# A change to a kernel

A Trainium2 kernel in raw Bass. Each change is traced through the code before it is run; then its result is given, and at the end why.

## The inputs

From the reference program:

~~~python
D_MODEL = 1024
BATCH = 1
SEQ = 256
DEPTH = 1
DEC_BATCH = 1
DEC_SEQ = 256
PAST_LEN = 128
PLE_DIM = 256
EPS = 1e-6
CONV_K = 4
SSD_HEADS = 16
SSD_HEAD_DIM = 64
SSD_INNER = SSD_HEADS * SSD_HEAD_DIM
SSD_GROUPS = 4
SSD_STATE = 128
SSD_XBC = SSD_INNER + 2 * SSD_GROUPS * SSD_STATE
SSD_CHUNK = 128
GDN_HEADS = 8
GDN_HEAD_DIM = 128
GDN_INNER = GDN_HEADS * GDN_HEAD_DIM
GDN_CHUNK = 64
PEER_HEADS = 8
PEER_KEYS = 128
PEER_EXPERTS = PEER_KEYS * PEER_KEYS
PEER_QDIM = 256
PEER_TOPK = 16
PEER_BLOCK = 128
IN_SIZES = (SSD_INNER, SSD_XBC, 2 * SSD_HEADS, 3 * GDN_INNER, GDN_INNER, 2 * GDN_HEADS, 2 * GDN_HEADS, D_MODEL, D_MODEL)
IN_COLS = sum(IN_SIZES)
IN_SPLITS = tuple(int(s) for s in np.cumsum(IN_SIZES)[:-1])
kernel_name = 'hybrid_bissd_bigdn_peer_encoder'
~~~

The reference program's inputs, by name, type and shape:

~~~text
x_prompt: float32 [1, 256, 1024]
x_sample: float32 [1, 256, 1024]
p_prompt: float32 [1, 1, 256, 256]
p_sample: float32 [1, 1, 256, 256]
norm_mix: float32 [1, 1024]
w_in: float32 [1, 1024, 9280]
ssd_conv_w: float32 [1, 4, 2048]
ssd_conv_b: float32 [1, 2048]
ssd_a_log: float32 [1, 2, 16]
ssd_dt_bias: float32 [1, 2, 16]
ssd_d: float32 [1, 16]
ssd_norm: float32 [1, 1024]
w_ssd_out: float32 [1, 1024, 1024]
gdn_conv_w: float32 [1, 4, 3072]
gdn_a_log: float32 [1, 2, 8]
gdn_dt_bias: float32 [1, 2, 8]
gdn_norm: float32 [1, 128]
w_gdn_out: float32 [1, 1024, 1024]
w_out: float32 [1, 1024, 1024]
norm_ffn: float32 [1, 1024]
peer_query: float32 [1, 1024, 2048]
peer_keys: float32 [1, 8, 2, 128, 128]
expert_u: float32 [1, 16384, 1024]
expert_v: float32 [1, 16384, 1024]
norm_ple: float32 [1, 1024]
w_ple_gate: float32 [1, 1024, 1024]
w_ple_proj: float32 [1, 256, 1024]
norm_final: float32 [1024]
~~~

## The kernel

This version passes the check below. Parts that the changes do not touch are left out, as marked.

~~~python
import numpy as np
import concourse.bass as bass
from concourse import mybir
from concourse.alu_op_type import AluOpType as ALU
ACT = mybir.ActivationFunctionType
AX = mybir.AxisListType
F32 = mybir.dt.float32
F32R = mybir.dt.float32r
U32 = mybir.dt.uint32
P = 128
SEQS = 2
L = 256
# ... lines 13 to 22 left out
PEER_H, PEER_K, TOPK = 8, 128, 16
NHZ = 2 * PEER_H
HK = PEER_H * TOPK
# ... lines 26 to 28 left out
DENSE = 3
TD = DENSE * P
PICK = T // P - DENSE
# ... lines 32 to 53 left out
class Steps:
    def __init__(self, eng, sem):
        self.eng, self.sem, self.base, self.k, self.i, self.per = eng, sem, 0, 0, None, 0
# ... lines 57 to 63 left out
    def done(self, ins):
        self.k += 1
        ins.then_inc(self.sem, 1)
        self.eng.wait_ge(self.sem, self.value())
def hold(eng, m, sem, value):
    eng.wait_ge(sem, value)
    eng.sem_inc(m.held[eng.engine], 1)
class Region:
    def __init__(self, nc, start, end):
        self.nc, self.at, self.end = nc, start, end
    def take(self, name, shape, dt=F32):
        size = 4 * int(np.prod(shape[1:]))
        size += -size % 32
        assert self.at + size <= self.end, (name, self.at + size - self.end)
        t = self.nc.alloc_sbuf_tensor_at(f"{name}_sb", shape, dt, offset=self.at)
        self.at += size
        return t
# ... lines 81 to 85 left out
AT_XT, AT_OG, AT_CH, AT_WORK, AT_END = 57.25, 73.25, 89.25, 169.25, 222.5
# ... lines 87 to 91 left out
def build(nc, ins, outs):
# ... lines 93 to 95 left out
    def sem(name):
        m.sems.append(nc.alloc_semaphore(name=name))
        return m.sems[-1]
    def region(start, end):
        return Region(nc, base + int(start * KB), base + int(end * KB))
    m.sem, m.region = sem, region
# ... lines 102 to 107 left out
    rows_at = r.at
# ... lines 109 to 114 left out
    m.g_dense = nc.dram_tensor("g_dense", (PEER_K, P, TD), F32, kind="Internal").ap()
# ... lines 116 to 125 left out
        last = pe.matmul(out, al, bh, start=False, stop=k == n - 1)
# ... lines 127 to 136 left out
class NormT:
    def __init__(self, nc, m, region, tag, col):
        self.nc, self.m, self.col = nc, m, col
        self.xs = region.take(f"{tag}_scaled", [P, TT, D])
        (self.sq_done, self.ms_done, self.root_done, self.vec, self.scaled, self.turned, self.high_done, self.out_done) = (
            m.sem(f"{tag}_{x}") for x in ("squares_done", "mean_done", "root_done", "vector_steps", "scaled_done", "turned",
                                          "high_done", "low_done"))
    def act(self, act, ready=lambda tt: None, between=lambda: None):
        m = self.m
        for tt in range(TT):
            ready(tt)
            act.activation(self.xs[:, tt, :], m.h[:, tt, :], ACT.Square,
                           accum_out=m.stat[:, 0, tt:tt + 1]).then_inc(self.sq_done, 1)
# ... lines 150 to 156 left out
    def dve(self, dve):
        m, st = self.m, Steps(dve, self.vec)
        dve.wait_ge(self.sq_done, TT)
        dve.tensor_scalar(m.stat[:, 1, :], m.stat[:, 0, :], 1.0 / D, EPS, ALU.mult, ALU.add).then_inc(self.ms_done, 1)
        dve.wait_ge(self.root_done, 1)
        st.done(dve.reciprocal(m.stat[:, 0, :], m.stat[:, 2, :]))
        for tt in range(TT):
# ... lines 164 to 171 left out
        for tt in range(TT):
# ... lines 173 to 191 left out
def project_stage(nc, m):
    norm = NormT(nc, m, m.region(AT_CH, AT_WORK), "mix_norm", COL_MIX)
    const_in, x_in = m.sem("constants_loaded"), [m.sem(f"tokens{tt}_loaded") for tt in range(TT)]
# ... lines 195 to 206 left out
    w_in = [m.sem(f"w_slot{j}_loaded") for j in range(2)]
    ws_in, small_high, small_low = m.sem("w_small_loaded"), m.sem("w_small_high"), m.sem("w_small_low")
    high, low = m.sem("w_high_done"), m.sem("w_low_done")
    prod, taps0, conv = m.sem("channels_product"), m.sem("centre_tap"), m.sem("other_taps")
    act_s, dve_s, act_small, dve_small = (m.sem(x) for x in ("conv_act_steps", "conv_dve_steps", "small_act", "small_dve"))
    small_prod, small_out, gate_out = m.sem("small_product"), m.sem("small_copied"), m.sem("gdn_decay_products")
    small_staged, small_turned = m.sem("small_staged"), m.sem("small_turned")
# ... lines 214 to 216 left out
    with nc.Block() as block:
# ... lines 218 to 325 left out
        def _(dve):
# ... lines 327 to 335 left out
            st.done(dve.tensor_tensor(z, m.small[:, :, 0:48], bias, ALU.add))
# ... lines 337 to 339 left out
            st.done(dve.tensor_scalar(nz, e, 2.0, None, ALU.add))
# ... lines 341 to 345 left out
            for c in co[-2:0:-1]:
                st.done(dve.scalar_tensor_tensor(q, q, c, e, ALU.add, ALU.mult))
            st.done(dve.scalar_tensor_tensor(q, q, co[0], s, ALU.add, ALU.mult))
            st.done(dve.tensor_scalar(z, z, 0.0, None, ALU.max))
            st.done(dve.scalar_tensor_tensor(m.small[:, :, 0:48], q, 2.0, z, ALU.mult, ALU.add))
# ... lines 351 to 353 left out
            with dve.Fori(0, TRIPS) as i:
                st.loop(i, 2 * TILES)
                for t in range(TILES):
# ... lines 357 to 360 left out
                    for n, (k, lo, hi) in enumerate(((0, 2, 0), (1, 1, 0), (3, 0, 1))):
                        yy = y[:, :, lo:L - hi]
                        xx = x[:, :, 0:L - lo] if lo else x[:, :, hi:L]
                        op = dve.scalar_tensor_tensor(yy, xx, tap(c, k), yy, ALU.mult, ALU.add)
# ... lines 365 to 371 left out
CH_X, CH_B, CH_C, CH_Q, CH_K, CH_V = 0, 8, 12, 16, 24, 32
def turn_stage(nc, m):
# ... lines 374 to 382 left out
    squared, summed, rooted, inverted, spread = (m.sem(x) for x in ("qk_squared", "qk_summed", "qk_rooted", "qk_inverted", "qk_spread"))
    scaled, turned, copied_a, copied_v = (m.sem(x) for x in ("qk_scaled", "turned", "turned_copied_act", "turned_copied_dve"))
    made, zeroed = m.sem("selectors_made"), m.sem("strip_zeroed")
    order = [(CH_X, m.xt), (CH_V, m.vt), (CH_K, m.kt)]
    HALF = 2
    with nc.Block() as block:
# ... lines 389 to 395 left out
        def _(act):
            for k in range(NQK):
                if k >= SLOTS:
                    act.wait_ge(summed, k - SLOTS + 1)
                act.activation(s2[:, k % SLOTS, :], m.ch[:, CH_Q + k, :], ACT.Square).then_inc(squared, 1)
            act.wait_ge(summed, NQK)
# ... lines 402 to 408 left out
        def _(pe):
            pe.wait_ge(made, 1)
            for k in range(NQK):
                pe.wait_ge(squared, k + 1)
                pe.matmul(m.ps[0:NQK, 0, :], strip[:, NQK - 1 - k:2 * NQK - 1 - k], s2[:, k % SLOTS, :], start=k == 0,
                          stop=k == NQK - 1).then_inc(summed, 1)
# ... lines 415 to 453 left out
def ssd_stage(nc, m):
# ... lines 455 to 457 left out
    sems = lambda name: [m.sem(f"ssd_{name}{s}") for s in range(SEQS)]
# ... lines 459 to 463 left out
    split_high, split_low = m.sem("decay_high"), m.sem("decay_low")
    sc, xd = per("masked_scores", [P, 2, 3, P]), per("x_dt", [P, 2, TS, SSD_R, SSD_P])
    staged, scored, stepped, summed, decayed = (sems(x) for x in ("staged", "scored", "steps_made", "summed", "decayed"))
    mixed, x_done, y_done, out_done = (sems(x) for x in ("mixed", "x_dt_done", "y_done", "out_done"))
    dve_s = m.sem("ssd_dve_steps")
    bank = lambda s, n: m.ps[:, 4 * s + n, :]
    with nc.Block() as block:
        @block.scalar
        def _(act):
# ... lines 473 to 476 left out
            with act.Fori(0, SSD_G) as g:
# ... lines 478 to 480 left out
                for d in range(2):
                    for s in range(SEQS):
                        act.wait_ge(summed[s], g * 2 + (d + 2))
# ... lines 484 to 487 left out
        def _(pool):
            pool.wait_ge(split_high, 1)
            pool.wait_ge(split_low, 1)
            with pool.Fori(0, SSD_G) as g:
                for d in range(2):
                    mask = sq(m, "ge" if d else "le").unsqueeze(1).broadcast_to([P, SSD_R, P])
                    for s in range(SEQS):
                        hold(pool, m, summed[s], g * 2 + (d + 1))
# ... lines 496 to 501 left out
        def _(pe):
            for s in range(SEQS):
                pe.sem_inc(summed[s], 1)
                pe.sem_inc(y_done[s], 1)
            pe.wait_ge(split_high, 2)
            with pe.Fori(0, SSD_G) as g:
# ... lines 508 to 514 left out
                for d in range(2):
                    before = "lt" if d else "gt"
                    for s in range(SEQS):
# ... lines 518 to 526 left out
                        last.then_inc(summed[s], 1)
# ... lines 528 to 538 left out
        def _(dve):
# ... lines 540 to 545 left out
            with dve.Fori(0, SSD_G) as g:
# ... lines 547 to 570 left out
                for s in range(SEQS):
# ... lines 572 to 575 left out
                    dve.tensor_tensor(xs[s], y, xs[s], ALU.add).then_inc(out_done[s], 1)
            st.end(SSD_G)
def gdn_stage(nc, m):
# ... lines 579 to 584 left out
    spare = m.region(AT_CH + 2 * CH_B, AT_CH + 2 * CH_Q)
    work = m.region(AT_WORK, AT_END - 4.25)
    def per(name, shape):
        size = 4 * int(np.prod(shape[1:]))
        return [(spare if spare.at + size <= spare.end else work).take(f"gdn_{name}{u}", shape) for u in U]
    halves = work.take("gdn_halves", [P, NL, P])
    sems = lambda name: [m.sem(f"gdn_{name}{u}") for u in U]
    kq = per("kq", [P, 2, L])
    steps, e, at, qk = (per(x, [P, 4, P]) for x in ("steps", "decay", "a_t", "qk"))
# ... lines 594 to 597 left out
    second_part, st8 = [x[:, 2:4, :] for x in at], [x[:, 2:4, :] for x in at]
    z, oq = first_part, invs
    (staged, kq_done, stepped, summed, decayed, weighed, a_made, levelled, inv_done, turned, first_done, second_done, y_done, y_copied,
     masked, qk_copied, p_done, split_done, u_done, vn_done, kd_done, s_done, s_copied, ks_done, z_done, w_done, o_done, out_done) = (
        sems(x) for x in ("staged", "kq", "steps_made", "summed", "decayed", "weighed", "a_made", "levelled",
# ... lines 603 to 605 left out
    dve_s, halves_in = m.sem("gdn_dve_steps"), m.sem("gdn_halves_loaded")
    nought = work.take("nought", [P, TD])
    cleared, nought_made = m.sem("gate_cells_cleared"), m.sem("nought_made")
# ... lines 609 to 614 left out
    with nc.Block() as block:
# ... lines 616 to 624 left out
        def _(act):
            with act.Fori(0, TRIPS) as i:
# ... lines 627 to 633 left out
                for u in U:
                    act.wait_ge(summed[u], i + 2)
# ... lines 636 to 668 left out
        def _(pool):
            pool.memset(nought[:, :], 0.0).then_inc(nought_made, 1)
            pool.wait_ge(halves_in, 16)
            with pool.Fori(0, TRIPS) as i:
                for u in U:
                    hh, s = lanes[u]
                    hold(pool, m, summed[u], i + 1)
# ... lines 676 to 679 left out
                def level(u, b):
                    pool.tensor_tensor(am[u], both(at[u]), pair(sq(m, f"lvl{b}")), ALU.mult).then_inc(levelled[u], 1)
# ... lines 682 to 700 left out
        def _(dve):
# ... lines 702 to 705 left out
            with dve.Fori(0, TRIPS) as i:
                st.loop(i, len(lanes))
                beta = lambda u, it: m.small[:, TS * lanes[u][1] + it % 2, bass.ds(i * HEADS + (48 + lanes[u][0] + it // 2 * GDN_H), 1)]
                for u in U:
# ... lines 710 to 712 left out
                    for it in range(4):
                        last = dve.scalar_tensor_tensor(at[u][:, it, :], qk[u][:, it, :], beta(u, it), kk[:, it % 2, 0, :],
                                                        ALU.mult, ALU.mult)
                    st.done(last)
                    dve.tensor_tensor(both(at[u]), both(at[u]), at[u][:, 2:4, :], ALU.add).then_inc(a_made[u], 1)
# ... lines 718 to 720 left out
                for lv in range(NL):
# ... lines 722 to 724 left out
                    for u in U:
                        if u in DVE_LANES and lv < NL - 1:
                            dve.wait_ge(y_done[u], i * NL + (lv + 1))
                            dve.tensor_tensor(am[u], both(at[u]), pair(sq(m, f"lvl{LEVELS[lv + 1]}")), ALU.mult).then_inc(levelled[u], 1)
# ... lines 729 to 740 left out
                for u in U:
# ... lines 742 to 746 left out
                    for n, it in enumerate(second):
                        t, c = TS * s + it % 2, bass.ds(i * HEADS + (hh + n * GDN_H), 1)
                        ks = bank4(u, 0)
                        dve.scalar_tensor_tensor(z[u][:, n, :], ks[:, 2 * n, :], m.ned[:, n, t, c],
                                                 m.vt[:, t, bass.ds(i * (HEADS * P) + hh * P, P)], ALU.mult, ALU.add)
                        last = dve.tensor_scalar(oq[u][:, it % 2, :], ks[:, 2 * n + 1, :], m.edk[:, n, t, c], None, ALU.mult)
                    last.then_inc(z_done[u], 1)
                for u in U:
                    hh, s = lanes[u]
                    dve.wait_ge(o_done[u], i + 1)
                    dve.tensor_tensor(m.og[:, TS * s:TS * s + TS, bass.ds(i * (HEADS * P) + hh * P, P)], both(bank4(u, 0)),
                                      oq[u][:, :, :], ALU.add).then_inc(out_done[u], 1)
            st.end(TRIPS)
        @block.tensor
        def _(pe):
            for u in U:
                pe.sem_inc(summed[u], 1)
                pe.sem_inc(ks_done[u], 1)
            with pe.Fori(0, TRIPS) as i:
                for u in U:
# ... lines 767 to 776 left out
                    last.then_inc(summed[u], 1)
# ... lines 778 to 830 left out
class Stream:
    def __init__(self, m, raw, split, tag, chunks):
# ... lines 833 to 836 left out
        self.loaded = [m.sem(f"{tag}_slot{j}_loaded") for j in range(2)]
        self.high_done, self.low_done, self.used, self.prod = (m.sem(f"{tag}_{x}") for x in ("high", "low", "first_half_used", "products"))
# ... lines 839 to 886 left out
def merge_stage(nc, m):
# ... lines 888 to 905 left out
    (silu, gated, squared, reduced, meaned, rooted, dve_s, scaled, turned, t_high, t_out, sig, mixed, m_high, m_low, added) = (
        m.sem(f"merge_{x}") for x in ("silu", "z_multiplied", "squared", "reduced", "meaned", "rooted", "dve_steps", "scaled",
                                      "turned", "turned_high", "turned_low", "gate_sigmoid", "mixed", "merged_high",
                                      "merged_low", "added"))
    n_x = (m.nh, m.nl)
    FIRST = (4, 8)
    with nc.Block() as block:
# ... lines 913 to 919 left out
        def _(pe):
            for p in range(4):
                stream.pe(pe, p, 4 * (p % 2), lambda tt: p < 2 or pe.wait_ge(silu, 4 * (p - 2) + tt + 1), n_x, True)
            for a in range(2):
# ... lines 924 to 933 left out
                for n in range(2):
                    for gate in range(2):
                        p = FIRST[a] + 2 * n + gate
                        def free(f):
                            if n == 0:
                                pe.wait_ge(t_out, KT * a + 4 * gate + f + 1)
                            else:
                                pe.wait_ge(sig if gate else mixed, 4 * (2 * a) + f + 1)
                        turned_in = lambda kt: n or gate or pe.wait_ge(t_out, KT * a + kt + 1)
                        stream.pe(pe, p, 4 * gate, free, n_x if gate else (yh, yl), False, turned_in)
# ... lines 944 to 997 left out
        def _(dve):
            st = Steps(dve, dve_s)
            def reduce(a, first):
                for tt in range(TT):
                    dve.wait_ge(squared, first + tt + 1)
                    dve.tensor_reduce(ss[:, a, tt, 0:G[a]], sqs[:, tt % 2, :].rearrange("p (g c) -> p g c", g=G[a]),
                                      AX.X, ALU.add).then_inc(reduced, 1)
# ... lines 1005 to 1021 left out
            for a in range(2):
                last = dve.tensor_scalar(ss[:, a, :, 0:G[a]], ss[:, a, :, 0:G[a]], G[a] / D, EPS, ALU.mult, ALU.add)
# ... lines 1024 to 1028 left out
            for a in range(2):
# ... lines 1030 to 1036 left out
                for n in range(2):
                    for f in range(4):
# ... lines 1039 to 1042 left out
                        else:
                            st.done(dve.tensor_tensor(sg[:, f, :], m.ps[:, f, :], sg[:, f, :], ALU.mult))
                            dve.tensor_tensor(o, o, sg[:, f, :], ALU.add).then_inc(mixed, 1)
# ... lines 1046 to 1050 left out
            for n in range(2):
                for tt in range(TT):
                    dve.wait_ge(prod, 4 * (12 + n) + tt + 1)
                    v = m.h[:, tt, n * CW:(n + 1) * CW]
                    dve.tensor_tensor(v, v, m.ps[:, 4 * n + tt, :], ALU.add).then_inc(added, 1)
def expert_stages(nc, m):
    g_dense = m.g_dense
    a_dense = nc.dram_tensor("a_dense", (PEER_K, P, T), F32, kind="Internal").ap()
    m.scores = m.region(AT_SCORES, AT_SCORES + 32).take("key_scores", [P, TT, NHZ, PEER_K])
    sel = m.region(AT_SCORES, AT_SCORES + KB_SELECTED)
    m.v_row, m.a_at = sel.take("chosen_expert", [P, PICK, HK], U32), sel.take("chosen_gelu_at", [P, PICK, HK], U32)
    m.v_gate = sel.take("chosen_gate", [P, PICK, HK])
    down = DownLoads(nc, m, g_dense, a_dense)
    for stage, args in ((query_stage, ()), (up_stage, (g_dense, a_dense, down)), (down_stage, (down, a_dense))):
        stage(nc, m, *args)
        end_stage(nc, m)
def query_stage(nc, m):
    r = m.region(AT_SCORES + 32, AT_END)
    norm = NormT(nc, m, r, "ffn_norm", COL_FFN)
    qT = r.take("queries", [P, NHZ, T])
    keys = r.take("keys", [P, NHZ, PEER_K])
    q_out, scored, s_out, keys_in = (m.sem(f"query_{x}") for x in ("copied", "scored", "scores_out", "keys_in"))
    stream = Stream(m, r, r, "query", [m.ins["peer_query"][n] for n in range(4)])
    with nc.Block() as block:
        @block.sync
        def _(sp):
            sp.dma_start(keys[:, :, :], m.ins["peer_keys"].rearrange("p (a k) -> p a k", k=PEER_K)).then_inc(keys_in, 16)
            stream.sp(sp)
        @block.gpsimd
        def _(pool):
            stream.pool(pool)
        @block.tensor
        def _(pe):
            norm.pe(pe)
            normed = lambda k: pe.wait_ge(norm.out_done, k + 1)
            for p in range(4):
                def free(f):
                    if p < 2:
                        normed(4 * p + f)
                    else:
                        pe.wait_ge(q_out, 4 * (p - 2) + f + 1)
                stream.pe(pe, p, 4 * (p % 2), free, (m.nh, m.nl), False, lambda kt: p or normed(kt))
            pe.wait_ge(keys_in, 16)
            pe.wait_ge(q_out, NHZ)
            for g in range(4 * TT):
                if g >= 8:
                    pe.wait_ge(s_out, g - 7)
                for a in range(4):
                    hz = 4 * (g % 4) + a
                    last = pe.matmul(m.ps[:, g % 8, a * P:(a + 1) * P], qT[:, hz, (g // 4) * P:(g // 4 + 1) * P], keys[:, hz, :],
                                     start=True, stop=True)
                last.then_inc(scored, 1)
        @block.scalar
        def _(act):
            norm.act(act, between=lambda: (stream.high(act, 0), stream.high(act, 1)))
            def copies(p):
                for f in range(4):
                    g = 4 * p + f
                    act.wait_ge(stream.prod, g + 1)
                    act.activation(qT[:, g, :], m.ps[:, g % 8, :], ACT.Copy).then_inc(q_out, 1)
            for p in range(4):
                stream.act(act, p, lambda: copies(p))
        @block.vector
        def _(dve):
            norm.dve(dve)
            for g in range(4 * TT):
                dve.wait_ge(scored, g + 1)
                dve.tensor_copy(m.scores[:, g // 4, 4 * (g % 4):4 * (g % 4) + 4, :].rearrange("p a k -> p (a k)"),
                                m.ps[:, g % 8, :]).then_inc(s_out, 1)
def up_stage(nc, m, g_dense, a_dense, down):
    RING = 4
    BLOCKS = PEER_K // RING
    PACE = 4.2
    FIRST = 12
    PREFETCH_AT = 100
    r = m.region(AT_SCORES + 32, AT_END - KB_DOWN)
    take = lambda name, shape, dt=F32: r.take(f"up_{name}", shape, dt)
    u, uh, ul = take("u", [P, RING, KT, P]), take("u_high", [P, RING, KT, P], F32R), take("u_low", [P, RING, KT, P], F32R)
    av = take("gelu", [P, RING, T])
    spare = take("spare", [P, NHZ * PEER_K])
    top_v, top_i, top_f = take("top_v", [P, NHZ, TOPK]), take("top_i", [P, NHZ, TOPK], U32), take("top_f", [P, NHZ, TOPK])
# ... lines 1132 to 1141 stand in the diff
    cells = g_dense.rearrange("j i t -> (j i t)").unsqueeze(1)
    exp_at = []
    with nc.Block() as block:
        @block.vector
        def _(dve):
            st = Steps(dve, dve_s)
            split = [FIRST, -62.0]
            def low_part():
                j, n = split[0], split[0] % RING
                dve.wait_ge(high, j + 1)
                dve.tensor_tensor(ul[:, n, :, :], u[:, n, :, :], bits32(uh[:, n, :, :]), ALU.subtract).then_inc(low_dve, 1)
                split[0] += 1
            def spent(us):
                split[1] += us
                if split[1] >= PACE and split[0] < PEER_K:
                    split[1] -= PACE
                    low_part()
            def top16(values, rest, v, i, us):
                st.done(dve.max(v[:, 0:8], values))
                dve.max_index(i[:, 0:8], v[:, 0:8], values)
                st.done(dve.match_replace(rest, v[:, 0:8], values, NEG))
                st.done(dve.max(v[:, 8:16], rest))
                last = dve.max_index(i[:, 8:16], v[:, 8:16], rest)
                spent(us)
                return last
            flat = lambda x: x.rearrange("p h k -> p (h k)")
            heads = lambda x: x.rearrange("p (h k) -> p h k", k=TOPK)
            grid = lambda x: x.rearrange("p (h k a) -> p h k a", h=PEER_H, k=TOPK)
            iota = sq(m, "iota")
            st.done(dve.tensor_reduce(token[:, 0:1], sq(m, "gt"), AX.X, ALU.add))
            for tt in range(1, TT):
                dve.tensor_scalar(token[:, tt:tt + 1], token[:, 0:1], float(tt * P), None, ALU.add)
            for tt in range(TT):
                scores = m.scores[:, tt, :, :]
                cand = flat(scores)
                for hz in range(NHZ):
                    last = top16(scores[:, hz, :], spare[:, hz * PEER_K:(hz + 1) * PEER_K], top_v[:, hz, :], top_i[:, hz, :], 1.7)
                st.done(last)
                dve.tensor_copy(top_f[:, :, :], top_i[:, :, :])
                tv = top_v[:, :, :].rearrange("p (h z) k -> p h z k", z=2)
                st.done(dve.tensor_tensor(grid(cand), tv[:, :, 0, :].unsqueeze(3).broadcast_to([P, PEER_H, TOPK, TOPK]),
                                          tv[:, :, 1, :].unsqueeze(2).broadcast_to([P, PEER_H, TOPK, TOPK]), ALU.add))
                spent(2.6)
                for h in range(PEER_H):
                    c, rest = (x[:, h * TOPK * TOPK:(h + 1) * TOPK * TOPK] for x in (cand, spare))
# ... lines 1187 to 1193 stand in the diff
                    if z == 0:
                        st.done(dve.tensor_scalar(part[:, :], flat(pos[:, :, :]), 4, None, ALU.logical_shift_right))
                    else:
                        st.done(dve.tensor_scalar(part[:, :], flat(pos[:, :, :]), 15, None, ALU.bitwise_and))
                    st.done(dve.tensor_copy(part_f[:, :], part[:, :]))
                    eq = spare[:, :].rearrange("p (n a) -> p n a", a=TOPK)
                    st.done(dve.tensor_tensor(eq, part_f[:, :].unsqueeze(2).broadcast_to([P, HK, TOPK]),
                                              iota[:, 0:TOPK].unsqueeze(1).broadcast_to([P, HK, TOPK]), ALU.is_equal))
                    spent(2.8)
                    tf = top_f[:, :, :].rearrange("p (h z) k -> p h z k", z=2)[:, :, z, :].unsqueeze(2)
                    st.done(dve.tensor_tensor(grid(spare[:, :]), grid(spare[:, :]), tf.broadcast_to([P, PEER_H, TOPK, TOPK]), ALU.mult))
                    spent(3.3)
                    st.done(dve.tensor_reduce(chosen[:, z, :], eq, AX.X, ALU.add))
                    spent(2.3)
                first, second = chosen[:, 0, :], chosen[:, 1, :]
                dve.wait_ge(exped, tt + 1)
                st.done(dve.tensor_reduce(sums[:, :], gate, AX.X, ALU.add))
                st.done(dve.reciprocal(sums[:, :], sums[:, :]))
                st.done(dve.tensor_tensor(gate, gate, sums[:, :].unsqueeze(2).broadcast_to([P, PEER_H, TOPK]), ALU.mult))
                st.done(dve.scalar_tensor_tensor(at_f[:, :], second, float(P), first, ALU.mult, ALU.add))
# ... lines 1214 to 1220 stand in the diff
                    dve.tensor_copy(m.v_row[:, tt - DENSE, :], part_f[:, :])
                spent(2.0)
            for n in range(split[0], PEER_K):
                low_part()
        @block.sync
        def _(sp):
            def load(j):
                sp.dma_start(u[:, j % RING, :, :].rearrange("p k i -> p (k i)"), eu[j]).then_inc(u_in[j % RING], 16)
            for n in range(RING):
                sp.sem_inc(a_stored[n], 16)
                load(n)
            for j in range(PEER_K):
                if j + RING < PEER_K:
                    if j < FIRST:
                        sp.wait_ge(low_pool, j + 1)
                    else:
                        sp.wait_ge(low_dve, j - FIRST + 1)
                    load(j + RING)
                sp.wait_ge(gelu, j + RING + 1)
                sp.dma_start(a_dense[j], av[:, j % RING, :]).then_inc(a_stored[j % RING], 16)
                if j in range(PREFETCH_AT, PREFETCH_AT + 2 * DOWN_J):
# ... lines 1242 to 1248 stand in the diff
                for j in range(DOWN_J):
                    down.load_weights(sp, b, b, j)
        @block.gpsimd
        def _(pool):
            for j in range(FIRST):
                n = j % RING
# ... lines 1255 to 1267 stand in the diff
            def split(j):
                n = j % RING
                act.wait_ge(u_in[n], 16 * (j // RING + 1))
                act.activation(uh[:, n, :, :], u[:, n, :, :], ACT.Copy).then_inc(high, 1)
            for n in range(RING):
                split(n)
# ... lines 1274 to 1280 stand in the diff
                act.wait_ge(prod, j + 1)
                act.wait_ge(a_stored[n], 16 * (j // RING + 1))
                act.activation(av[:, n, :], m.ps[:, n, :], ACT.Gelu).then_inc(gelu, 1)
                if j + RING < PEER_K:
                    split(j + RING)
        @block.tensor
        def _(pe):
            def key(n, gelus):
                pe.wait_ge(gelu, gelus)
                products(pe, m.ps[:, n, :], [(uh[:, n, k, :], ul[:, n, k, :]) for k in range(KT)],
                         [(m.nh[:, k, :], m.nl[:, k, :]) for k in range(KT)]).then_inc(prod, 1)
            with pe.Fori(0, FIRST // RING) as i:
                for n in range(RING):
                    pe.wait_ge(low_pool, i * RING + (n + 1))
                    key(n, i * RING + (n + 1))
            with pe.Fori(0, BLOCKS - FIRST // RING) as i:
                for n in range(RING):
                    pe.wait_ge(low_dve, i * RING + (n + 1))
                    key(n, i * RING + (FIRST + n + 1))
class DownLoads:
    def __init__(self, nc, m, g_dense, a_dense):
        r = m.region(AT_END - KB_DOWN, AT_END)
        self.v = r.take("down_v", [P, 2, DOWN_J, D])
        self.a, self.g = (r.take(f"down_{x}", [P, 2, DOWN_J, TD]) for x in ("gelu", "gates"))
        self.v_in, self.a_in, self.g_in = ([nc.alloc_semaphore(name=f"down_{x}{b}_loaded") for b in range(2)] for x in "vag")
        self.ev = m.ins["expert_v"].rearrange("p (j n) -> p j n", n=D)
        self.ad, self.gd = (x.rearrange("j i t -> i j t") for x in (a_dense, g_dense))
    def load_v(self, sp, n, b, j):
        sp.dma_start(self.v[:, b, j:j + 1, :], self.ev[:, bass.ds(n * DOWN_J + j, 1), :]).then_inc(self.v_in[b], 16)
    def load_weights(self, sp, n, b, j):
        sp.dma_start(self.a[:, b, j:j + 1, :], self.ad[:, bass.ds(n * DOWN_J + j, 1), 0:TD]).then_inc(self.a_in[b], 16)
        sp.dma_start(self.g[:, b, j:j + 1, :], self.gd[:, bass.ds(n * DOWN_J + j, 1), :]).then_inc(self.g_in[b], 16)
def down_stage(nc, m, down, a_dense):
    JB = DOWN_J
    NB = PEER_K // JB
    BANKS = 2 * DENSE
    HALF = JB // 2
    r = m.region(AT_SCORES + KB_SELECTED, AT_END - KB_DOWN)
    take = lambda name, shape, dt=F32: r.take(f"down_{name}", shape, dt)
    v, a, g, v_in, a_in, g_in = down.v, down.a, down.g, down.v_in, down.a_in, down.g_in
    vh, vl = ([take(f"v{b}_{x}", [P, JB, D], F32R) for b in range(2)] for x in ("high", "low"))
    wh, wl = take("w_high", [P, 2, JB, TD], F32R), take("w_low", [P, 2, JB, TD], F32R)
    odd = take("odd_rows_sum", [P, PICK, D])
    picked, w4 = take("picked_gelu", [P, PICK, HK]), take("picked_weights", [P, 2, PICK, JB])
    sums = lambda u: (m.h[:, DENSE + u, :], odd[:, u, :])
    m.sems += v_in + a_in + g_in
    sem = lambda name: m.sem(f"down_{name}")
    prod, weighed, w_high, w_low, v_high, v_low_pool, v_low_dve, picked_w, taken, zeroed = (
        sem(x) for x in ("products", "weighed", "w_high_done", "w_low_done", "v_high_done", "v_low_pool", "v_low_dve",
                         "picked_weights_done", "rows_taken", "odd_zeroed"))
    row_in = [sem(f"row{s}_gathered") for s in range(ROW_SLOTS)]
    gelu_in = [sem(f"gelu{b}_gathered") for b in range(2)]
    gelus = a_dense.rearrange("j i t -> (j i t)").unsqueeze(1)
    experts = m.ins["expert_v"].rearrange("p (j n) -> (p j) n", n=D)
    with nc.Block() as block:
        @block.sync
        def _(sp):
            with sp.Fori(1, NB // 2) as i:
                for b in range(2):
                    sp.wait_ge(w_low, i * (2 * JB) + (b - 1) * JB)
                    for j in range(JB):
                        down.load_weights(sp, i * 2 + b, b, j)
                    sp.wait_ge(v_low_pool, i * (2 * HALF) + (b - 1) * HALF)
                    sp.wait_ge(v_low_dve, i * (2 * HALF) + (b - 1) * HALF)
                    for j in range(JB):
                        down.load_v(sp, i * 2 + b, b, j)
        @block.scalar
        def _(act):
            with act.Fori(0, NB // 2) as i:
                for b in range(2):
                    act.wait_ge(v_in[b], i * (16 * JB) + 16 * JB)
                    act.wait_ge(prod, i * 2 + (b + 1))
                    for j in range(JB):
                        act.activation(vh[b][:, j, :], v[:, b, j, :], ACT.Copy).then_inc(v_high, 1)
                    for j in range(JB):
                        act.wait_ge(weighed, i * (2 * JB) + (b * JB + j + 1))
                        act.activation(wh[:, b, j, :], a[:, b, j, :], ACT.Copy).then_inc(w_high, 1)
        @block.gpsimd
        def _(pool):
            def gather(n):
                for u in range(PICK):
                    for k in range(n * JB, (n + 1) * JB):
                        at = bass.IndirectOffsetOnAxis(ap=m.a_at[:, u, k:k + 1], axis=0)
                        pool.indirect_dma_start(picked[:, u, k:k + 1], None, gelus, at).then_inc(gelu_in[n % 2], 16)
                for u in range(PICK):
                    for q in range(JB):
# ... lines 1367 to 1370 left out
                        at = bass.IndirectOffsetOnAxis(ap=m.v_row[:, u, n * JB + q:n * JB + q + 1], axis=0)
                        pool.indirect_dma_start(m.rows[:, s, :], None, experts, at).then_inc(row_in[s], 16)
# ... lines 1373 to 1381 left out
        def _(dve):
# ... lines 1383 to 1397 left out
            def weights(i, b):
# ... lines 1399 to 1401 left out
                dve.tensor_tensor(w4[:, b, :, :], picked[:, :, k], m.v_gate[:, :, k], ALU.mult).then_inc(picked_w, 1)
            def rows(i, b):
                n = i * 2 + b
                dve.wait_ge(picked_w, n + 1)
                for u in range(PICK):
                    for q in range(JB):
# ... lines 1408 to 1410 left out
                        dve.scalar_tensor_tensor(out, m.rows[:, s, :], w4[:, b, u, q:q + 1], out, ALU.mult, ALU.add).then_inc(taken, 1)
# ... lines 1412 to 1429 left out
            dve.wait_ge(taken, HK * PICK + 2)
            dve.tensor_tensor(m.h[:, DENSE:TT, :], m.h[:, DENSE:TT, :], odd[:, :, :], ALU.add)
            dve.wait_ge(prod, NB + 2)
            for q in range(BANKS):
                half, tt = divmod(q, DENSE)
                o = m.h[:, tt, half * CW:(half + 1) * CW]
                dve.tensor_tensor(o, o, m.ps[:, q, :], ALU.add)
        @block.tensor
        def _(pe):
            pe.sem_inc(prod, 2)
            def tile(q):
                half, tt = divmod(q, DENSE)
# ... lines 1442 to 1471 left out
def output_stage(nc, m):
# ... lines 1473 to 1481 left out
    (g_out, gate, added, squared, meaned, rooted, dve_s, y_done, p_in, stored) = (
        m.sem(f"ple_{x}") for x in ("projected", "gate", "added", "squared", "meaned", "rooted", "dve_steps",
                                    "y_done", "p_loaded", "stored"))
    stream = Stream(m, r, r, "ple", [m.ins["w_ple_gate"][n] for n in range(2)])
    with nc.Block() as block:
        @block.sync
        def _(sp):
# ... lines 1489 to 1492 left out
            for tt in range(TT):
                sp.wait_ge(y_done, tt + 1)
                sp.dma_start(m.outs[tt // TS][0, (tt % TS) * P:(tt % TS + 1) * P, :], y[:, tt, :]).then_inc(stored, 16)
            sp.wait_ge(stored, 16 * TT)
# ... lines 1497 to 1500 left out
        def _(pe):
            norm.pe(pe)
            normed = lambda k: pe.wait_ge(norm.out_done, k + 1)
            for n in range(2):
# ... lines 1505 to 1507 left out
                for tt in range(TT):
                    if n:
                        pe.wait_ge(added, tt + 1)
# ... lines 1511 to 1513 left out
                if n:
                    stream.pe(pe, n, 0, lambda tt: pe.wait_ge(gate, tt + 1), (m.nh, m.nl), True)
        @block.scalar
        def _(act):
            norm.act(act, between=lambda: (stream.high(act, 0), stream.high(act, 1)))
            def gates(n):
                for tt in range(TT):
                    g = 4 * n + tt
                    act.wait_ge(stream.prod, g + 1)
                    if g >= 4:
                        act.wait_ge(added, g - 3)
                    act.activation(sg[:, g % 4, :], m.ps[:, g % 4, :], ACT.Sigmoid).then_inc(gate, 1)
            for n in range(2):
                stream.act(act, n, lambda: gates(n))
            for tt in range(TT):
                act.wait_ge(added, 4 + tt + 1)
                act.activation(y[:, tt, :], m.h[:, tt, :], ACT.Square, accum_out=fin[:, 0, tt:tt + 1]).then_inc(squared, 1)
# ... lines 1531 to 1533 left out
        def _(dve):
            norm.dve(dve)
            st = Steps(dve, dve_s)
            for g in range(8):
                n, tt = divmod(g, 4)
                dve.wait_ge(gate, g + 1)
# ... lines 1540 to 1542 left out
                dve.tensor_tensor(o, o, sg[:, tt, :], ALU.add).then_inc(added, 1)
            dve.wait_ge(squared, TT)
            dve.tensor_scalar(fin[:, 1, :], fin[:, 0, :], 1.0 / D, EPS, ALU.mult, ALU.add).then_inc(meaned, 1)
# ... lines 1546 to 1551 left out
def layouts(**a):
# ... lines 1553 to 1557 left out
    at = np.cumsum([0, 1024, 2048, 32, 3072, 1024, 16, 16, 1024, 1024])
    part = lambda n: w[:, at[n]:at[n + 1]]
    conv_w = np.concatenate([part(1), part(3)], axis=1)
    gates = np.concatenate([part(0), part(7), part(4), part(8)], axis=1)
# ... lines 1562 to 1572 left out
    d = {
# ... lines 1574 to 1578 left out
        "w_gates": chunk(gates),
# ... lines 1580 to 1600 left out
~~~

## The check

Each version is built for the chip and then run in the instruction-level simulator with its race detector on. The run must end, and the outputs must be finite and agree with the reference within bounds. A version can fail by a data race, a semaphore race, a deadlock, NaN or inf, wrong values, a read of memory that it has not written, or a refusal by the build. The simulator fills memory that was never written with NaN and refuses most reads of bytes that still belong to an earlier tile. The race detector takes semaphore waits and drains, with what follows from them, as order. Queue order serves between TensorE's matmuls and transposes, except in the row-tile case below; on another engine it does not order a compute instruction's write after an earlier compute instruction's read, whatever the distance. It also counts as data races, when nothing orders them, two engines on one PSUM bank and 32-partition quadrant, reads included; two matmuls from different row tiles of one tiling mode into one bank and quadrant; and two Pool instructions in which different Q7 cores both read or both write the same 16 partitions, the cores being counted from each operand's start partition. A wait on an engine's compute instruction covers its earlier compute instructions. Most reads of SBUF or PSUM bytes last written under another tensor's name are refused, padding included.

## Change 1, to the kernel above

~~~diff
--- before.py
+++ after.py
@@ -1132,10 +1132,11 @@
     best, pos, part = take("best", [P, PEER_H, TOPK]), take("pos", [P, PEER_H, TOPK], U32), take("part", [P, HK], U32)
     part_f, sums, token = take("part_f", [P, HK]), take("sums", [P, PEER_H]), take("token", [P, TT])
     chosen, at_f = take("chosen", [P, 2, HK]), take("place", [P, HK])
-    gates, place = take("gates", [P, DENSE, HK]), take("gate_at", [P, DENSE, HK], U32)
+    gates, place = take("gates", [P, HK]), take("gate_at", [P, DENSE, HK], U32)
+    summed = take("gates_summed", [P, DENSE, HK])
     sem = lambda name: m.sem(f"up_{name}")
     dve_s, exped, placed, maxed = (sem(x) for x in ("dve_steps", "gate_exp", "gates_placed", "best_less_max"))
-    added = [sem(f"gates_added{tt}") for tt in range(DENSE)]
+    stored = [sem(f"gates_stored{tt}") for tt in range(DENSE)]
     u_in, a_stored = [sem(f"u{n}_loaded") for n in range(RING)], [sem(f"gelu{n}_stored") for n in range(RING)]
     high, low_dve, low_pool, prod, gelu = sem("u_high_done"), sem("u_low_dve"), sem("u_low_pool"), sem("products"), sem("gelu_done")
     eu = m.ins["expert_u"]
@@ -1187,7 +1188,7 @@
                     last = top16(c, rest, best[:, h, :], pos[:, h, :], 2.4)
                 st.done(last)
                 top1 = best[:, :, 0:1].broadcast_to([P, PEER_H, TOPK])
-                gate = heads(gates[:, tt, :] if tt < DENSE else m.v_gate[:, tt - DENSE, :])
+                gate = heads(gates[:, :] if tt < DENSE else m.v_gate[:, tt - DENSE, :])
                 dve.tensor_tensor(gate, best[:, :, :], top1, ALU.subtract).then_inc(maxed, 1)
                 exp_at.append(split[0])
                 for z in range(2):
@@ -1214,7 +1215,14 @@
                 st.done(dve.scalar_tensor_tensor(at_f[:, :], at_f[:, :], float(TD if tt < DENSE else T),
                                                  token[:, tt:tt + 1].broadcast_to([P, HK]), ALU.mult, ALU.add))
                 if tt < DENSE:
-                    dve.tensor_copy(place[:, tt, :], at_f[:, :]).then_inc(placed, 1)
+                    dve.tensor_copy(place[:, tt, :], at_f[:, :])
+                    for k in range(HK):
+                        last = dve.scalar_tensor_tensor(spare[:, k % TOPK * HK:(k % TOPK + 1) * HK], at_f[:, :], at_f[:, k:k + 1], gates[:, :], ALU.is_equal, ALU.mult,
+                                                        accum_out=summed[:, tt, k:k + 1])
+                        if k % TOPK == TOPK - 1:
+                            last.then_inc(placed, 1)
+                            dve.wait_ge(placed, tt * PEER_H + k // TOPK + 1)
+                            spent(4.2)
                 else:
                     dve.tensor_copy(m.a_at[:, tt - DENSE, :], at_f[:, :])
                     st.done(dve.scalar_tensor_tensor(part_f[:, :], first, float(PEER_K), second, ALU.mult, ALU.add))
@@ -1242,7 +1250,7 @@
                     b, n = divmod(j - PREFETCH_AT, DOWN_J)
                     down.load_v(sp, b, b, n)
             for tt in range(DENSE):
-                sp.wait_ge(added[tt], 16 * HK)
+                sp.wait_ge(stored[tt], 16 * HK)
             for n in range(RING):
                 sp.wait_ge(a_stored[n], 16 * (BLOCKS + 1))
             for b in range(2):
@@ -1255,13 +1263,13 @@
                 pool.wait_ge(high, j + 1)
                 pool.tensor_tensor(ul[:, n, :, :], u[:, n, :, :], bits32(uh[:, n, :, :]), ALU.subtract).then_inc(low_pool, 1)
             for tt in range(DENSE):
-                pool.wait_ge(placed, tt + 1)
                 for h in range(PEER_H):
+                    pool.wait_ge(placed, tt * PEER_H + h + 1)
                     if h:
-                        pool.wait_ge(added[tt], 16 * TOPK * h)
+                        pool.wait_ge(stored[tt], 16 * TOPK * h)
                     for k in range(h * TOPK, (h + 1) * TOPK):
                         at = bass.IndirectOffsetOnAxis(ap=place[:, tt, k:k + 1], axis=0)
-                        pool.indirect_dma_start(cells, at, gates[:, tt, k:k + 1], None, compute_op=ALU.add).then_inc(added[tt], 16)
+                        pool.indirect_dma_start(cells, at, summed[:, tt, k:k + 1], None).then_inc(stored[tt], 16)
         @block.scalar
         def _(act):
             act.sem_inc(gelu, RING)
@@ -1274,7 +1282,7 @@
             for j in range(PEER_K):
                 for tt in range(TT):
                     if j == max(exp_at[tt] - RING + 1, 0):
-                        gate = gates[:, tt, :] if tt < DENSE else m.v_gate[:, tt - DENSE, :]
+                        gate = gates[:, :] if tt < DENSE else m.v_gate[:, tt - DENSE, :]
                         act.wait_ge(maxed, tt + 1)
                         act.activation(gate, gate, ACT.Exp).then_inc(exped, 1)
                 n = j % RING
~~~

### Trace

1. The hunks in order.
   - Allocation: `gates` shrinks from `[P, DENSE, HK]` to `[P, HK]`. `summed` `[P, DENSE, HK]` is new. The three `added` semaphores become three `stored`.
   - DVE: the gate view for a dense tile becomes `gates[:, :]`.
   - DVE: after `place[:, tt, :]` come 128 `scalar_tensor_tensor` per dense tile. They dump into `spare`, have `accum_out=summed[:, tt, k:k + 1]`, and increment `placed` once per 16. Each group has a self-wait and `spent(4.2)`.
   - SP: the final wait uses `stored[tt]`.
   - Pool: the `placed` wait moves inside `h`. The scatter source is `summed`, and `compute_op=ALU.add` is gone.
   - ACT: the Exp view for dense tiles is `gates[:, :]`.

2. Space. `gates` falls from 1536 to 512 bytes and `summed` adds 1536, so the net growth is 512 bytes per partition. The printed takes sum as follows:
   - u, uh and ul 49152; av 8192; spare 8192; top_* 3072;
   - best, pos and part 1536; part_f 512; sums 32; token 32;
   - chosen 1024; place in fp32 512; gates 512; gate_at 1536; summed 1536.

   The total is 75840 bytes. The bounds `AT_SCORES` and `KB_DOWN` are in omitted lines, so the slack cannot be formed. The growth is small.

3. Does `gates`, now shared by tiles, get overwritten early? In tile 0 DVE writes it with the subtract (`maxed` 1), and ACT runs Exp in place after `act.wait_ge(maxed, tt + 1)`. DVE waits `exped` 1, then reduces and multiplies with `st.done`. The 128 new instructions read it.
   - Tile 1's subtract is a DVE write after DVE reads, which queue order does not cover.
   - The k=127 instruction increments `placed` to 8, and DVE runs `dve.wait_ge(placed, 0*8 + 7 + 1)` = 8 before `spent`. A wait on an engine's compute instruction covers its earlier compute instructions, so all 128 reads are done.
   - For tile 1 the waits are 9 to 16, and for tile 2 they are 17 to 24.
   - ACT's access for tile 0 is covered by `exped` 1, and its access for tile 1 by `maxed` 2.

   The subtract to `gates` is ordered on both sides.

4. Are the operands of the new instruction ready? `at_f` is last written by an `st.done` instruction, so both the stream and the pointer scalar `at_f[:, k:k + 1]` are waited for. That matters because the Trainium skill's VectorE page says a `[P,1]` scalar written by the previous op is read stale without a semaphore. `gates` is also last written under `st.done`, ahead of the `at_f` steps. All operands are fp32 in SBUF, and the tile allocations start at partition 0, so the unlike-quadrant hang does not arise.

5. `spare` slots. k=0 writes columns 0..127, k=15 writes 1920..2047, and the width is NHZ*PEER_K = 2048, so the dump fits. k=16 reuses slot 0.
   - The wait after k=15 (`placed` 1) orders the write after write.
   - Before k=0, the last user of `spare` is `tensor_reduce(chosen[:, z, :], eq, ...)` under `st.done`.
   - After k=127 the wait precedes tile 1's `match_replace` into `spare`.

   Inside a group the 16 slots are disjoint. Each instruction writes its own `summed` column.

6. Does the arithmetic equal the former accumulate? `(at_f == at_f[k]) * gates`, summed over 128 columns, gives the total gate of every choice of this token with the same cell. `at_f` is (second*128 + first)*384 + token, at most 128*128*384 - 1 = 6291455, below 2^24, so equality is exact. Every duplicate cell then receives the same total, up to identical rounding since the column order is the same. This needs the accumulator to add and to start fresh per instruction. The skill's DVE pages describe an accumulator output but do not say which operation this form takes. With add the value is right; with a product it would be wrong. This remains a moderate doubt, and so does the builder's acceptance of `accum_out` here.

7. Pool reads. For tile tt and head h, Pool waits `placed` at tt*8+h+1. The first values are 1, 2 and 3; tile 1 head 3 gives 12; the last is 24. DVE increments after columns 16h..16h+15 are finished, exactly the columns of `range(h * TOPK, (h + 1) * TOPK)`.
   - The copy to `place[:, tt, :]` has no increment of its own. It is earlier on DVE than the k=15 instruction, whose increment covers it.
   - DVE writing columns 16.. while the DMAs read columns 0..15 touches different bytes.
   - `summed` and `place` have one row per tile, so no later tile overwrites a DMA source.

8. DRAM writes without add. Within one DMA, each partition is a different token, so the indices are unique, as the skill's DMA page demands for a scatter. Within one head the 16 choices are distinct candidates, hence distinct experts. Across heads the same cell may recur: h=1 waits `stored[0]` 16*16*1 = 256, which equals everything issued for h=0. h=7 waits 1792. Different tiles have tokens offset by 128, hence different cells. Experts chosen once or by several heads all end at the full total, whichever head stores last. Unchosen cells still rely on the earlier zeroing, whose lines are mostly omitted and untouched. The gather in the passing code uses the same call without `compute_op`, so a plain copy is expressible.

9. Semaphore counts. `placed` is raised only by DVE. Pool's and DVE's waits both name values of that single ordered stream. `stored[tt]` receives 128 DMAs × 16 = 2048, and SP waits `16 * HK` = 2048. Each intermediate Pool wait asks for the full count of what was issued on it, so no partial completions of a later DMA can satisfy it.

10. Can the extra `spent(4.2)` calls upset the schedule? One tile was worth 27.2 + 2.6 + 19.2 + 16.8 + 2.0 = 67.8, and four make 271.2. The dense tiles add 3*8*4.2 = 100.8. Less 62, this is 310, at 4.2 each about 73 low parts. `split[0]` therefore reaches about 85, below 128, and the closing loop does the rest.
    - `exp_at` shifts, but it is recorded by the DVE body before ACT's is traced. For `exp_at` = E, ACT runs Exp at j = E-3, having split keys 0..E.
    - DVE reached `maxed` after low parts only below E, so it needed `high` ≤ E, which was already given.
    - ACT's earlier iterations need products of keys ≤ E-4, whose low parts are done. With E=12, j=9.
    - After `maxed`, DVE's further low parts need more `high`, which ACT supplies once past the Exp.

    No cycle forms. Pool finishes its `FIRST` splits before its first `placed` wait, so PE's `low_pool` waits are not delayed.

11. Ring safety. A new low part writes `ul[:, n]` after `high` j+1. ACT issues that split only after gelu j-4, which follows `prod`, so PE has finished with the slot. The earlier calls to `low_part` do not bypass this wait.

12. Weighing. The riskiest new access is the reuse of `gates` and `spare` across tiles and groups, closed by `dve.wait_ge(placed, tt * PEER_H + k // TOPK + 1)`. The plain scatter of duplicate cells is closed by `pool.wait_ge(stored[tt], 16 * TOPK * h)` together with equal totals. What remains is the accumulator's operation in `scalar_tensor_tensor` and the unseen region bound. Neither shows a fault in the printed lines. The forecast is a pass.

Verdict before the run: it passes the check (chance of passing: 82 in 100).

### Result

The version passed the check. It also gave the right result on a Trainium2 chip.

## Why change 1 passed

A near version failed with a data race:

~~~text
RaceCondition: Single-core race (core 0)
WRITE(up_same_expert_sb_6680) without proper synchronization with prior op WRITE(up_same_expert_sb_6680) which is DVE instruction #1052, but this WRITE is only synchronized with DVE instructions through #1050.
[cut]
~~~

From that version to this one:

~~~diff
--- before.py
+++ after.py
@@ -1134,5 +1134,5 @@
     chosen, at_f = take("chosen", [P, 2, HK]), take("place", [P, HK])
     gates, place = take("gates", [P, HK]), take("gate_at", [P, DENSE, HK], U32)
-    same, summed = take("same_expert", [P, HK]), take("gates_summed", [P, DENSE, HK])
+    summed = take("gates_summed", [P, DENSE, HK])
     sem = lambda name: m.sem(f"up_{name}")
     dve_s, exped, placed, maxed = (sem(x) for x in ("dve_steps", "gate_exp", "gates_placed", "best_less_max"))
@@ -1218,8 +1218,9 @@
                     dve.tensor_copy(place[:, tt, :], at_f[:, :])
                     for k in range(HK):
-                        last = dve.scalar_tensor_tensor(same[:, :], at_f[:, :], at_f[:, k:k + 1], gates[:, :], ALU.is_equal, ALU.mult,
+                        last = dve.scalar_tensor_tensor(spare[:, k % TOPK * HK:(k % TOPK + 1) * HK], at_f[:, :], at_f[:, k:k + 1], gates[:, :], ALU.is_equal, ALU.mult,
                                                         accum_out=summed[:, tt, k:k + 1])
                         if k % TOPK == TOPK - 1:
                             last.then_inc(placed, 1)
+                            dve.wait_ge(placed, tt * PEER_H + k // TOPK + 1)
                             spent(4.2)
                 else:
@@ -1265,4 +1266,6 @@
                 for h in range(PEER_H):
                     pool.wait_ge(placed, tt * PEER_H + h + 1)
+                    if h:
+                        pool.wait_ge(stored[tt], 16 * TOPK * h)
                     for k in range(h * TOPK, (h + 1) * TOPK):
                         at = bass.IndirectOffsetOnAxis(ap=place[:, tt, k:k + 1], axis=0)
~~~

The easiest break was the throwaway output of the 128 new `scalar_tensor_tensor` instructions per dense tile. Only `accum_out` is wanted, yet the elementwise result is still a write. The near version sent every one to `same[:, :]`, with no wait in its `k` loop that covers the preceding instruction; the only waits there are those on `high` that `spent(4.2)` can reach through `low_part`. The message is a write of `up_same_expert` against an earlier DVE write of it, #1052, with synchronization only through #1050. The message does not print the later instruction's id, but in the printed lines only the instructions of this loop write `same`.

The deciding rule is shown by the message: queue order alone does not order two DVE writes to the same bytes. A wait or an explicit drain has to cover the earlier one.

Here the output goes to `spare[:, k % TOPK * HK:(k % TOPK + 1) * HK]`, 16 disjoint slots of 128 columns that fill 2048 columns. The slot first repeats at k=16, after `dve.wait_ge(placed, tt * PEER_H + k // TOPK + 1)` has covered k=0 to 15. The k=127 wait also covers the reads of `gates[:, :]` before the next tile's subtract rewrites it, and the dumps before the next `match_replace` writes `spare`. Before k=0, the reduce that reads `eq` in `spare` is under `st.done`. Both the slots and the wait are needed: slots alone would collide at k=16 (not run).

The trace in hindsight. The forecast was right. Step 5 decided it, finding 16 disjoint slots and the wait before slot 0 is reused; step 3 did the same for `gates`. Recounted: 75840 bytes, largest cell 6291455, `placed` ending at 24, 2048 per `stored` semaphore, and `split[0]` near 85. Step 6's doubt about the accumulator operation and the builder's acceptance of `accum_out` is settled by the simulator pass and the right result on the chip. Step 2's open bound is settled for the build. Step 8's reliance on zeroed cells rested on left-out lines.

To carry over. When a loop of DVE instructions is added for its accumulator output, check where the unused elementwise result lands: each reuse of those bytes needs a wait or an explicit drain covering the earlier write, so count the slots against the distance between waits or drains. Check that the same wait or drain covers the last reads of any buffer now shared between tiles.
